# A change to a kernel

A Trainium2 kernel in Tile. Each change is traced through the code before it is run; then its result is given, and at the end why.

## The inputs

From the reference program:

~~~python
D_MODEL = 1024
BATCH = 1
SEQ = 1024
DEPTH = 1
D_FF = 2816
SSM_WIDTH = 512
SSM_GROUP = 16
SSM_GROUPS = SSM_WIDTH // SSM_GROUP
SSM_STATE = 64
DT_MIN = 1e-3
DT_MAX = 1e-1
ATT_HEADS = 8
ATT_HEAD_DIM = 64
ATT_WIDTH = ATT_HEADS * ATT_HEAD_DIM
GRID_W = 64
WIN_H = 8
WIN_W = 16
IN_COLS = SSM_WIDTH + 3 * ATT_WIDTH + 2 * D_MODEL
SPLITS = (SSM_WIDTH,
          SSM_WIDTH + ATT_WIDTH,
          SSM_WIDTH + 2 * ATT_WIDTH,
          SSM_WIDTH + 3 * ATT_WIDTH,
          SSM_WIDTH + 3 * ATT_WIDTH + D_MODEL)
EPS = 1e-6
NEG_INF = -1e30
kernel_name = "hybrid_s5_natten_macaron_encoder"
~~~

The reference program's inputs, by name, type and shape:

~~~text
x: float32 [1, 1024, 1024]
ffn1_norm: float32 [1, 1024]
ffn1_w_gate: float32 [1, 1024, 2816]
ffn1_w_up: float32 [1, 1024, 2816]
ffn1_w_down: float32 [1, 2816, 1024]
mix_norm: float32 [1, 1024]
w_in: float32 [1, 1024, 4096]
ssm_a_re_fwd: float32 [1, 32, 64]
ssm_a_im_fwd: float32 [1, 32, 64]
ssm_log_dt_fwd: float32 [1, 32]
ssm_b_re_fwd: float32 [1, 32, 64, 16]
ssm_b_im_fwd: float32 [1, 32, 64, 16]
ssm_c_re_fwd: float32 [1, 32, 16, 64]
ssm_c_im_fwd: float32 [1, 32, 16, 64]
ssm_a_re_bwd: float32 [1, 32, 64]
ssm_a_im_bwd: float32 [1, 32, 64]
ssm_log_dt_bwd: float32 [1, 32]
ssm_b_re_bwd: float32 [1, 32, 64, 16]
ssm_b_im_bwd: float32 [1, 32, 64, 16]
ssm_c_re_bwd: float32 [1, 32, 16, 64]
ssm_c_im_bwd: float32 [1, 32, 16, 64]
ssm_d: float32 [1, 512]
ssm_w_glu: float32 [1, 512, 512]
ssm_b_glu: float32 [1, 512]
att_rpb: float32 [1, 8, 15, 31]
w_branch_ssm: float32 [1, 512, 1024]
w_branch_att: float32 [1, 512, 1024]
w_out: float32 [1, 1024, 1024]
ffn2_norm: float32 [1, 1024]
ffn2_w_gate: float32 [1, 1024, 2816]
ffn2_w_up: float32 [1, 1024, 2816]
ffn2_w_down: float32 [1, 2816, 1024]
final_norm: float32 [1024]
~~~

## The kernel

This version passes the check below. Parts that the changes do not touch are left out, as marked.

~~~python
import itertools
import math
import concourse.bass as bass
import concourse.tile as tile
from concourse import mybir
F32 = mybir.dt.float32
F32R = mybir.dt.float32r
I32 = mybir.dt.int32
AF = mybir.ActivationFunctionType
ALU = mybir.AluOpType
PSUM = bass.MemoryType.PSUM
DRAM = bass.MemoryType.DRAM
P = 128
KD = 8
NT = 1024
HALF = 512
# ... lines 17 to 22 left out
NG = 32
NB = 16
# ... lines 25 to 36 left out
class Weights:
# ... lines 38 to 40 left out
        self.units, self.split, self.at = [], 0, 0
# ... lines 42 to 79 left out
    def blocks(self, p):
        st = self.pairs[p]
        if "S" in st:
            return
        i = st["raw"]
        self.load(i + 2)
        x, y = self.tiles[i], self.tiles[i + 1]
        a11, a12, a21, a22 = x[:, :HALF], x[:, HALF:], y[:, :HALF], y[:, HALF:]
        s3, s2, s4 = (self.spool.tile([P, HALF], F32, tag="ws4", name="ws", bufs=6) for _ in range(3))
        m = lambda o, u, v: lambda: self.nc.vector.tensor_tensor(out=o, in0=u, in1=v, op=ALU.add)
        self.steps += [m(s3, a11, a21), m(s2, s3, a22), m(a21, a21, a22), m(s4, a12, s2)]
        st["S"] = {1: a11, 6: s2, 2: a12, 7: s3, 5: a21, 4: a22, 3: s4}
        st["left"] = {0: {1, 2}, 1: {4, 5}}
# ... lines 93 to 146 left out
    def prepare(self, upto):
        while self.split < min(upto, len(self.units)):
            self.prepare_one()
# ... lines 150 to 155 left out
    def next(self, ahead=2):
        if ahead is not None:
            self.prepare(self.at + 1 + ahead)
        got = self.parts.pop(self.at)
        self.at += 1
        return got
class Body:
    def __init__(self, nc, tc, a, out):
        self.nc, self.tc, self.a, self.out = nc, tc, a, out
    def mm(self, out, lhsT, rhs, start=True, stop=True, go_on=False):
        self.nc.tensor.matmul(out, lhsT, rhs, start=start, stop=stop, skip_group_check=go_on)
    def bank(self, name="ps"):
        return self.psum.tile([P, HALF], F32, tag="ps", name=name, bufs=8)
# ... lines 169 to 171 left out
    def square_add(self, st, h, eng=None, sl=WHOLE):
# ... lines 173 to 189 left out
    def rstd(self, st, half, then=None, n=HALF, keep=True, at=0):
        nc = self.nc
        ps, m = self.bank(), n // P
        for t in range(m):
            self.mm(ps[:, 2 * t : 2 * t + 2], st["acc"][:, at + t * P : at + t * P + P], self.ones[:, 0:2])
        new = lambda x: self.const.tile([P, 8], F32, tag=x, name=x, bufs=2)
        y = self.rt[half] = new("rt")
        self.rsqrt(y[:, : 2 * m], ps[:, : 2 * m], new("rtt")[:, : 2 * m], new("rtm")[:, : 2 * m])
# ... lines 198 to 203 left out
        def spread():
            ps = self.bank()
            self.mm(ps[:, :n], self.ones, diag[:, :n])
            if keep:
                self.rs[half] = self.const.tile([P, HALF], F32, tag="rs", name="rs", bufs=2)
                nc.scalar.copy(self.rs[half][:, :n], ps[:, :n])
            if then:
                then(self.rs[half] if keep else ps)
        self.defer(1, spread)
    def enter(self, h, k, half, gcol, u, pool, tag):
# ... lines 214 to 216 left out
        lo = pool.tile([P, HALF], F32R, tag=tag, name="ul", bufs=n)
        g = self.vecs[:, gcol + k : gcol + k + 1]
        nc.scalar.activation(out=hi, in_=h[k][half], func=AF.Copy, scale=g)
        nc.vector.scalar_tensor_tensor(
            out=lo, in0=h[k][half], scalar=g, in1=hi.bitcast(F32), op0=ALU.mult, op1=ALU.subtract
# ... lines 222 to 233 left out
    def split(self, hi, lo, x):
        self.nc.scalar.copy(hi, x)
        self.nc.vector.tensor_tensor(out=lo, in0=x, in1=hi.bitcast(F32), op=ALU.subtract)
    def normed(self, h, gcol, u, place):
        nc = self.nc
        sts, order = [{}, {}], [[], []]
        def parts(d, half):
            self.enter(h, d, half, gcol, u, *place[half])
# ... lines 242 to 250 left out
    def passes(self, banks, w, cols, xh, xl, ks, halves=(0, 1), first=True, last=True):
        wh, wl = w
        n = len(ks)
        for part, xs in ((wh, (xh, xl)), (wl, (xh,))):
            for i, k in enumerate(ks):
                for j, x in enumerate(xs):
                    for half in halves:
                        st = first and part is wh and i == 0 and j == 0
                        sp = last and part is wl and i == n - 1
                        self.mm(banks[half], part[:, cols(i)], x[k][half], st, sp)
# ... lines 261 to 286 left out
    def scale(self, x, k, half, gcol, rs):
# ... lines 288 to 291 left out
    def combine(self, x, gcol=None):
# ... lines 293 to 296 left out
        less = lambda o, u, v: nc.vector.scalar_tensor_tensor(
            out=o, in0=u, scalar=-1.0, in1=v, op0=ALU.mult, op1=ALU.subtract
        )
        f = {2: [], 3: []}
        small = lambda: self.tmp.tile([P, HALF], F32, tag="act", name="tf", bufs=ACT)
        def part(q, j, src, big):
            T.setdefault(q, ([], []))
            pool, tag, n = (self.big, "b", None) if j < big else (self.tmp, "act", ACT)
# ... lines 305 to 308 left out
        def parts(q, src, big):
            for j in range(4):
                part(q, j, src, big)
        def ahead():
            for j in range(4):
                f[3].append(small())
                f[2].append(small())
                m(f[3][j], b22[j], b12[j], ALU.subtract)
                less(f[2][j], f[3][j], b11[j])
        g = lambda k: self.vecs[:, gcol + k : gcol + k + 1]
        def pre(j):
            gh, d = (self.big.tile([P, HALF], F32, tag="b", name="tf") for _ in (0, 1))
            nc.scalar.activation(out=gh, in_=b12[j], func=AF.Copy, scale=g(j))
            nc.vector.scalar_tensor_tensor(out=d, in0=b22[j], scalar=g(j + 4), in1=gh, op0=ALU.mult, op1=ALU.subtract)
            b12[j] = gh
            f[3].append(d)
        def ahead_scaled(rs):
            for j in range(4):
                f[2].append(small())
# ... lines 328 to 332 left out
            for j in range(4):
                self.scale(x, j + 4, 1, gcol, rs)
        def diff(o, u, v):
            for j in range(4):
                m(o[j], u[j], v[j], ALU.subtract)
# ... lines 338 to 351 left out
    def activated(self, f, t, u, v):
        to = lambda q, x: self.nc.sync.dma_start(out=self.tq[q - 1, f // 2], in_=x)
        def sum_to(q, o, x, y, sign=1.0):
            def go():
                self.nc.vector.scalar_tensor_tensor(
                    out=o, in0=x, scalar=sign, in1=y, op0=ALU.mult, op1=ALU.subtract
                ) if sign < 0 else self.nc.vector.tensor_tensor(out=o, in0=x, in1=y, op=ALU.subtract)
# ... lines 359 to 371 left out
    def work(self, n=1):
        for _ in range(min(n, len(self.todo))):
            self.todo.pop(0)()
    def gate_up_plain(self, f, uh, ul, after):
        W = self.W
        col = lambda i: slice(i * P, i * P + P)
        wg, wu = W.next(1), W.next(1)
        got = []
        for half in (0, 1):
# ... lines 381 to 398 left out
    def gate_up(self, plain, after):
        nc, W = self.nc, self.W
        fs = range(plain, NF)
        order = [(f, q) for q in FIRST for f in fs[:2]] + [(f, q) for f in fs[2:] for q in THEN]
        st = {f: {} for f in fs}
        bank_of = {1: "a", 2: "a", 6: "b", 7: "b", 4: "b", 5: "c", 3: "c"}
        add = lambda o, u, v: nc.vector.tensor_tensor(out=o, in0=u, in1=v, op=ALU.add)
        new = lambda n: self.tmp.tile([P, HALF], F32, tag="act", name=n, bufs=ACT)
        for n, (f, q) in enumerate(order):
            s = st[f]
            wh, wl = W.next(None)
# ... lines 410 to 415 left out
            for j in range(4):
                c = slice(j * P, j * P + P)
                self.mm(ps, wh[:, c], xh[j], first and j == 0, False, go_on)
                self.mm(ps, wh[:, c], xl[j], False, False, go_on)
            for j in range(4):
                c = slice(j * P, j * P + P)
                self.mm(ps, wl[:, c], xh[j], False, j == 3, go_on)
            if q == 1:
                s["t"] = new("t")
                nc.scalar.copy(s["t"], ps)
            elif q == 6:
                s["u"] = new("u")
                add(s["u"], s["t"], ps)
            elif q == 7:
                s["v"] = new("v")
                add(s["v"], s["t"], ps)
            elif q == 5:
                add(s["v"], s["v"], ps)
                nc.scalar.activation(out=s["v"], in_=s["v"], func=AF.Silu, scale=-1.0)
            elif q == 4:
                add(s["t"], s["t"], ps)
                nc.scalar.activation(out=s["t"], in_=s["t"], func=AF.Silu, scale=-1.0)
# ... lines 438 to 468 left out
    def down_split(self, n):
        raw, parts = self.early
        if n < 7 * NP and n not in parts:
            hi, lo = (self.tmp.tile([P, HALF], F32R, tag="act", name="ap", bufs=ACT) for _ in (0, 1))
            self.split(hi, lo, raw.pop(n))
            parts[n] = (hi, lo)
    def feed_down(self, h, src, done, spans):
        nc, W = self.nc, self.W
        parts = self.early[1]
        loads = [(k, half) for ks, half in ((range(4), 1), (range(4, KD), 0), (range(4, KD), 1), (range(4), 0)) for k in ks]
        def load():
            if loads:
                k, half = loads.pop(0)
                nc.sync.dma_start(out=h[k][half], in_=src[k][:, hs(half)])
        blocks = {
# ... lines 484 to 487 left out
        def product(w, x, i, bank, sl, first, last, go_on):
            (wh, wl), (xh, xl) = w, x
            c = slice(i * P, i * P + P)
            o = bank[:, sl]
            self.mm(o, wh[:, c], xh[:, sl], first, False, go_on)
            self.mm(o, wh[:, c], xl[:, sl], False, False, go_on)
            self.mm(o, wl[:, c], xh[:, sl], False, last, go_on)
        def add(i, row, half, bank, ends, sl=WHOLE):
# ... lines 496 to 500 left out
        at = 0
        for q in THEN:
# ... lines 503 to 507 left out
            for p in range(NP - TAIL * (q == 3)):
                for n in range(at + 1, at + 5):
                    self.down_load(n)
                w = W.next(3)
                x = parts.pop(at)
                for i in range(4):
                    product(w, x, i, mine[i], WHOLE, first and p == 0, p == NP - 1, not first)
                for n in (at + 1, at + 2):
# ... lines 516 to 519 left out
                at += 1
            if q != 3:
                work(NF)
                into, ends = blocks[q]
# ... lines 524 to 526 left out
        last = range(at, at + TAIL)
        units = [W.next(1 if n == at + TAIL - 1 else 2) for n in last]
# ... lines 529 to 533 left out
        for j, sl in enumerate(spans):
            for i in range(4):
                for n in last:
                    product(units[n - at], parts[n], i, mine[i], sl, False, n == last[-1], True)
                while ended:
                    add(*ended.pop(0))
# ... lines 540 to 542 left out
        while ended:
            add(*ended.pop(0))
        work(NF)
    def ssm_params(self, pool, keep):
# ... lines 547 to 551 left out
        def new():
            count[0] += 1
            return pool.tile([P, NG], F32, tag="sp", name=f"sp{count[0]}", bufs=14)
        def tt(x, y, op, out=None):
            out = new() if out is None else out
            nc.vector.tensor_tensor(out=out, in0=x, in1=y, op=op)
            return out
        def ts(x, s1, op0, s2=None, op1=None, out=None):
            out = new() if out is None else out
# ... lines 561 to 565 left out
        def stt(x, s, y, op0, op1, out=None):
            out = new() if out is None else out
# ... lines 568 to 570 left out
        def nearest(x, scale):
            n = ts(x, scale, ALU.mult, MAGIC, ALU.add)
            return ts(n, MAGIC, ALU.subtract, out=n)
# ... lines 574 to 589 left out
        def sincos(x):
# ... lines 591 to 612 left out
            tt(eb, ec, ALU.subtract, out=eb)
            tt(q, q, ALU.mult, out=q)
            ts(q, 4.0, ALU.is_equal, out=q)
            tt(ea, q, ALU.subtract, out=ea)
# ... lines 617 to 621 left out
            tt(c, s, ALU.subtract, out=c)
# ... lines 623 to 627 left out
        sn, cs = sincos(zi)
        yield
        L = pool.tile([P, 2, 9, NG], F32, name="lpow")
        def cmul(o, x, y, n):
            t = pool.tile([P, 4, NG], F32, tag="sc", name="sc", bufs=2)
            u = pool.tile([P, 4, NG], F32, tag="sc", name="sc", bufs=2)
            t, u = t[:, :n], u[:, :n]
            tt(x[0], y[0], ALU.mult, out=t)
            tt(x[1], y[1], ALU.mult, out=u)
            tt(t, u, ALU.subtract, out=o[0])
            tt(x[0], y[1], ALU.mult, out=t)
            tt(x[1], y[0], ALU.mult, out=u)
            tt(t, u, ALU.add, out=o[1])
        def lam(k, n=1):
            return (L[:, 0, k : k + n, :], L[:, 1, k : k + n, :])
        def wide(k, n):
            return tuple(x.to_broadcast([P, n, NG]) for x in lam(k))
        nc.vector.memset(L[:, 0, 0, :], 1.0)
        nc.vector.memset(L[:, 1, 0, :], 0.0)
        tt(mag, cs, ALU.mult, out=L[:, 0, 1, :])
        tt(mag, sn, ALU.mult, out=L[:, 1, 1, :])
# ... lines 649 to 654 stand in the diff
        tt(den, t, ALU.add, out=den)
        nc.vector.reciprocal(t, den)
        nr, ni = ts(L[:, 0, 1, :], 1.0, ALU.subtract), L[:, 1, 1, :]
        self.f = keep.tile([P, 2, NG], F32, name="sf")
        u, v = tt(nr, are, ALU.mult), tt(ni, aim, ALU.mult)
        tt(u, v, ALU.add, out=u)
        tt(u, t, ALU.mult, out=self.f[:, 0, :])
        tt(ni, are, ALU.mult, out=u)
        tt(nr, aim, ALU.mult, out=v)
        tt(u, v, ALU.subtract, out=u)
        tt(u, t, ALU.mult, out=self.f[:, 1, :])
        yield
        self.rho = keep.tile([P, NG], F32, name="rho")
        tt(mag, mag, ALU.mult, out=mag)
        tt(mag, mag, ALU.mult, out=mag)
        tt(mag, mag, ALU.mult, out=self.rho)
        self.cosines = keep.tile([P, 7, NG], F32, name="cosines")
        self.sines = keep.tile([P, 7, 2, NG], F32, name="sines")
        for i in range(9):
            t, u = tt(cs, cs, ALU.mult), tt(sn, sn, ALU.mult)
            v = tt(cs, sn, ALU.mult)
            if i > 1:
                cs, sn = self.cosines[:, i - 2], self.sines[:, i - 2, 1]
            tt(t, u, ALU.subtract, out=cs)
# ... lines 679 to 712 stand in the diff
        )
        nc.sync.dma_start(out=self.k0s[q], in_=o)
# ... lines 715 to 763 stand in the diff
            power = lambda c: w[:, c, b].rearrange("p c g s -> p (c g) s").unsqueeze(3).to_broadcast(sh)
            row = lambda v: v.rearrange("p c g k -> p (c g) k").unsqueeze(2).to_broadcast(sh)
            m = lambda o, x, y, op: self.nc.vector.tensor_tensor(out=o, in0=x, in1=y, op=op)
            m(f(o), power(0), row(x), ALU.mult)
            m(f(t), power(1), row(y), ALU.mult)
            flat = lambda v: v.rearrange("p c g s k -> p (c g s k)")
            m(flat(o), flat(o), flat(t), ALU.add)
# ... lines 771 to 790 stand in the diff
        for c in (0, 1):
            for g in (0, 1):
                o = (2 * c + g) * P
                nc.tensor.transpose(ps[:, o : o + P], st["le"][:, c, g].rearrange("p s c -> p (s c)"), self.ident)
        let = pool.tile([P, 2, 2, P], F32, tag="let", name="let", bufs=2)
        nc.scalar.copy(let.rearrange("p a b c -> p (a b c)"), ps)
        st["let"] = let
        ps = self.bank()[0:32, 0 : 2 * P]
        for g in (0, 1):
            for c in (0, 1):
                self.mm(
                    ps[:, g * P : g * P + P],
                    st["pad"][:, c, g].rearrange("p d c -> p (d c)"),
                    st["lo"][:, c, g].rearrange("p t c -> p (t c)"),
                    c == 0,
# ... lines 806 to 808 left out
        nc.scalar.copy(o.rearrange("p g c -> p (g c)"), ps)
# ... lines 810 to 812 left out
    def ssm_loads(self, b):
        nc, pool, st = self.nc, self.ssm, self.ss[b]
        st["m"] = pool.tile([P, 2, P], F32, tag="mm", name="sm", bufs=3)
# ... lines 816 to 822 left out
    def ssm_enter(self, b):
        nc, pool, st = self.nc, self.ssm, self.ss[b]
        ps = self.bank().rearrange("p (c g j) -> p c g j", c=2, g=2)
        for c in (0, 1):
            for g in (0, 1):
                self.mm(ps[:, c, g], st["let"][:, c, g], st["u"][:, g])
        e = pool.tile([P, 2, 2, P], F32, tag="ev", name="ev", bufs=1)
        nc.scalar.copy(e[0:64], ps[0:64])
        nc.scalar.copy(e[64:128].rearrange("p c g j -> p (c g) j"), ps[64:128].rearrange("p c g j -> p (c g) j")[:, :, ::-1])
        st["e"] = e
    def rotate(self, x, st):
        nc, pool = self.nc, self.ssm
        tab, gs = st["tab"]
        c = tab[:, 0, gs, :].rearrange("p g j -> p (g j)")
        s = tab[:, 1, gs, :].rearrange("p g j -> p (g j)")
        ta = pool.tile([P, 2, 2 * P], F32, tag="ta", name="ta", bufs=1)
        tb = pool.tile([P, 2, 2 * P], F32, tag="tb", name="tb", bufs=1)
        xx = x.rearrange("p c g j -> p c (g j)")
        nc.vector.tensor_tensor(out=ta, in0=xx, in1=c.unsqueeze(1).to_broadcast([P, 2, 2 * P]), op=ALU.mult)
        nc.vector.tensor_tensor(out=tb, in0=xx, in1=s.unsqueeze(1).to_broadcast([P, 2, 2 * P]), op=ALU.mult)
        return ta, tb
    def ssm_scan(self, b):
        nc, pool, st = self.nc, self.ssm, self.ss[b]
        ta, tb = self.rotate(st["e"], st)
# ... lines 847 to 849 left out
        nc.vector.tensor_tensor(out=f(w[:, 0]), in0=ta[:, 0], in1=tb[:, 1], op=ALU.add)
        nc.vector.tensor_tensor(out=f(w[:, 1]), in0=ta[:, 1], in1=tb[:, 0], op=ALU.subtract)
        for c in (0, 1):
            for g in (0, 1):
                r = self.rho[:, 2 * b + g : 2 * b + g + 1].to_broadcast([P, P])
# ... lines 855 to 857 left out
        ta, tb = self.rotate(w, st)
# ... lines 859 to 861 left out
        ta, tb = f(ta), f(tb)
        for c, op in ((0, ALU.subtract), (1, ALU.add)):
            nc.vector.tensor_tensor(out=ta[:, c], in0=ta[:, c], in1=tb[:, 1 - c], op=op)
        f = lambda x: x.rearrange("p c g j -> p (c g) j")
        s2, x2 = f(s), f(ta)
        nc.scalar.copy(s2[0:64, :, 1:P], x2[0:64, :, 0 : P - 1])
        nc.scalar.copy(s2[64:128, :, P - 2 :: -1], x2[64:128, :, 0 : P - 1])
        st["s"] = s
    def ssm_leave(self, b):
        nc, pool, st = self.nc, self.ssm, self.ss.pop(b)
        ps = self.bank()[:, 0 : 2 * P]
        for g in (0, 1):
            o = ps[:, g * P : g * P + P]
            self.mm(o, st["m"][:, g], st["u"][:, g], True, False)
            for c in (0, 1):
                self.mm(o, st["lo"][:, c, g].rearrange("p t c -> p (t c)"), st["s"][:, c, g], False, c == 1)
        y = pool.tile([P, 2, P], F32, tag="sy", name="sy", bufs=1)
        nc.scalar.copy(y.rearrange("p g j -> p (g j)"), ps)
        for g in (0, 1):
            o = (2 * b + g) * 16
            nc.scalar.dma_start(out=self.ys[o : o + 16].rearrange("c (t j) -> t c j", t=8), in_=y[:, g])
# ... lines 883 to 891 stand in the diff
            if 0 <= n - 3 < NB:
                self.ssm_enter(n - 3)
            yield
            scan = self.ssm_scan(n - 3) if 0 <= n - 3 < NB else iter(())
            next(scan, None)
            yield
            if 0 <= n - 4 < NB:
                self.ssm_leave(n - 4)
            yield
            next(scan, None)
            yield
            next(scan, None)
# ... lines 904 to 919 stand in the diff
            yield
    def plan_mix(self, W):
        a = self.a
        for i in range(4):
            W.plan(a["w_in"][i])
        for i in range(16, 32):
            W.plan(a["w_in"][i])
        for i in range(8):
            W.plan(a["w_v"][i % 4])
        for hp in range(4):
            W.plan(a["w_in"][4 + hp])
            W.plan(a["w_in"][8 + hp])
        for i in range(4):
            W.plan(a["w_glu"][i])
        for i in range(8):
# ... lines 935 to 937 left out
    def ssm_inputs(self, u, pool, side):
        nc, W = self.nc, self.W
        col = lambda i: slice(i * P, i * P + P)
# ... lines 941 to 953 left out
                    nc.sync.dma_start(
                        out=self.zs[4 * c + b].rearrange("(s c) g j -> g c s j", s=8)[g],
                        in_=z[o : o + 16].rearrange("p (s j) -> p s j", s=8),
                    )
        for c in range(4):
            w = W.next()
            banks = {}
            for halves in ((0,), (1,)) if c == 0 else ((0, 1),):
                banks.update({half: self.bank() for half in halves})
                ks = [*range(4, KD), *range(4)]
                self.run(self.passes(banks, w, lambda i: col(ks[i]), *u, ks, halves))
                self.poke()
            waiting.append((c, banks))
            if c:
                while self.later:
# ... lines 969 to 974 stand in the diff
        for c in range(16):
            w = W.next()
            banks = [self.bank(), self.bank()]
            yield from self.passes(banks, w, lambda i: slice(i * P, i * P + P), *u, range(KD))
            for half in (0, 1):
                g = self.ssm.tile([P, HALF], F32, tag="g", name="g", bufs=2)
                nc.scalar.copy(g, banks[half])
                nc.sync.dma_start(out=self.gs[c, :, hs(half)], in_=g)
    def values(self, u, V):
        nc, W = self.nc, self.W
        for half in (0, 1):
            banks = [self.bank() for _ in range(4)]
            for q in range(4):
                wh, wl = W.next()
                for part, xs in ((wh, u), (wl, u[:1])):
                    for i in (0, 1):
                        k = 2 * q + i
                        for j, x in enumerate(xs):
                            for t in range(4):
                                self.mm(
# ... lines 995 to 998 left out
            for t in range(4):
                v = self.big.tile([P, HALF], F32, tag="b", name="V")
                nc.scalar.activation(out=v, in_=banks[t], func=AF.Copy, scale=self.rt[half][:, 2 * t : 2 * t + 1])
                V.append(v)
    def heads(self, u):
        nc, W = self.nc, self.W
        box = {}
        def queries_keys(hp, own, stage):
            got = []
            for which in (0, 1):
                w = W.next()
                banks = [self.bank(), self.bank()]
                if hp == 3 and which:
                    for k in range(KD):
                        yield from self.passes(
                            banks, w, lambda i: slice(k * P, k * P + P), *u, [k], (0, 1), k == 0, k == KD - 1
                        )
                else:
                    yield from self.passes(banks, w, lambda i: slice(i * P, i * P + P), *u, range(KD))
                place = (self.big, "b", None) if own else (self.mix, "qk", 8)
                new = lambda: place[0].tile([P, HALF], F32R, tag=place[1], name="qk", bufs=place[2])
                hi, lo = ([new(), new()] for _ in (0, 1))
                scale = 1.0 if which else -0.125
                for half in (0, 1):
                    t = stage.tile([P, HALF], F32, tag="st", name="qt", bufs=4)
                    nc.vector.tensor_tensor(out=t, in0=banks[half], in1=self.rs[half], op=ALU.mult)
                    nc.scalar.activation(out=hi[half], in_=t, func=AF.Copy, scale=scale)
                    nc.vector.scalar_tensor_tensor(
                        out=lo[half], in0=t, scalar=scale, in1=hi[half].bitcast(F32), op0=ALU.mult, op1=ALU.subtract
# ... lines 1028 to 1031 left out
    def attend(self, V, queries_keys, box, y, s, at):
        nc, pool = self.nc, self.mix
        bm = self.bm
        def fill(n):
            for _ in range(n):
                if next(filler, "end") == "end" and not jobs and not loaded:
                    next(ahead, None)
        def window(c):
            return max(c - 1, 0), min(c + 1, 7)
        def scores(hp, c):
# ... lines 1042 to 1044 left out
            q = slice((c % 4) * P, (c % 4) * P + P)
            for half in (0, 1):
                a, b = max(lo, 4 * half), min(hi, 4 * half + 3)
                kk = slice((a - 4 * half) * P, (b - 4 * half + 1) * P)
                for i, (x, y) in enumerate(((qh, kh), (ql, kh), (qh, kl)) if a <= b else ()):
                    for e in (0, 1):
                        r = slice(64 * e, 64 * e + 64)
                        self.mm(ps[e][:, (a - lo) * P : (b - lo + 1) * P], x[c // 4][r, q], y[half][r, kk], i == 0, i == 2)
            return ps
        def soften(h, c, ps):
# ... lines 1055 to 1060 left out
            nc.vector.tensor_tensor_reduce(
                out=s[:, :n], in0=ps[:, :n], in1=t[:, f0 : f0 + n], scale=1.0, scalar=3.0e38,
                op0=ALU.add, op1=ALU.min, accum_out=sm[:, 0:1],
            )
            nc.scalar.activation(
                out=s[:, :n], in_=s[:, :n], func=AF.Exp, bias=sm[:, 0:1], scale=-1.0, accum_out=sm[:, 1:2]
# ... lines 1067 to 1075 left out
        def turn(c, s):
# ... lines 1077 to 1082 left out
            nc.scalar.copy(pt[:, : n * P], ps[:, : n * P])
            return pt
        out = {}
        def values(hp, c, pt):
# ... lines 1087 to 1091 left out
            for i in range(lo, hi + 1):
                for e in (0, 1):
                    o = ps[64 * e : 64 * e + 64, (c % 4) * P : (c % 4) * P + P]
                    d = slice((2 * hp + e) * 64, (2 * hp + e) * 64 + 64)
                    self.mm(o, V[i][:, d], pt[e][:, (i - lo) * P : (i - lo + 1) * P], i == lo, i == hi)
# ... lines 1097 to 1100 left out
            elif c % 4 == 3:
                hi, lo = (self.big.tile([P, HALF], F32R, tag="b", name="at") for _ in (0, 1))
                self.split(hi, lo, ps)
                at[0][3][half], at[1][3][half] = hi, lo
        items = [(hp, c) for hp in range(4) for c in range(8)]
        jobs = [(y, self.sd, i, half, 0.5) for i in range(4) for half in (0, 1)]
        jobs += [(at, self.ya, i, half, 1.0) for i in range(3) for half in (0, 1)]
        stage, loaded = {}, []
        end = len(items)
# ... lines 1110 to 1113 left out
        ahead = self.merge_ahead(at)
        fill(FILL[0])
        for n in range(end + 3):
# ... lines 1117 to 1127 left out
            for _ in range(2 * (n >= end)):
                next(ending, None)
# ... lines 1130 to 1133 left out
            if 0 <= n - 3 < end:
                values(*items[n - 3], stage.pop(n - 3))
            if n > FETCH:
                while loaded:
                    self.fetched(loaded.pop(0))
            for _ in range(RATE[min(max(n - FETCH, 0), len(RATE) - 1)]):
                if jobs and (len(jobs) > 6 or n > GLU + 4 and len(jobs) > 2 or n >= LATE):
                    loaded.append(self.fetch(jobs.pop(0), pool))
        self.run(ahead)
        self.run(ending)
    def bias(self, h):
# ... lines 1145 to 1149 left out
        for i in (0, 1):
# ... lines 1151 to 1154 left out
            nc.gpsimd.tensor_tensor(out=t, in0=self.mask[:, i, :], in1=raw[:, ::-1], op=ALU.subtract)
# ... lines 1156 to 1161 left out
    def gelu(self):
# ... lines 1163 to 1167 left out
        for n in range(9):
# ... lines 1169 to 1179 left out
            if n:
                i, j = (n - 1) // 2, (n - 1) % 2
                q, yj = qs.pop(n - 1), ys[i][:, hs(j)]
                nc.scalar.activation(out=q, in_=q, func=AF.Tanh, scale=math.sqrt(2.0 / math.pi))
                for half in (0, 1):
                    fv = fs[i][half].rearrange("p (c t r) -> p c t r", c=4, t=8)
                    c = slice(4 * half, 4 * half + 4)
# ... lines 1187 to 1194 left out
    def glu(self, y, held):
        nc, W = self.nc, self.W
        for d in range(4):
            w = W.next()
            banks = [self.bank(), self.bank()]
            yield from self.passes(banks, w, lambda i: slice(i * P, i * P + P), *y, range(4))
            for half in (0, 1):
                g = self.big.tile([P, HALF], F32, tag="b", name="gy")
# ... lines 1203 to 1206 left out
        for d, half, _ in held:
            t = self.big.tile([P, HALF], F32, tag="b", name="gt")
# ... lines 1209 to 1211 left out
    def glu_end(self, y, held, s):
# ... lines 1213 to 1223 left out
        for i, (d, half, g) in enumerate(held):
            sigmoid(i + 2)
            times(i + 1)
            hi, lo = (self.big.tile([P, HALF], F32R, tag="b", name="sp") for _ in (0, 1))
# ... lines 1228 to 1231 left out
        t = pool.tile([P, HALF], F32, tag="st", name="ft", bufs=4)
        self.nc.sync.dma_start(out=t, in_=job[1][job[2], :, hs(job[3])])
        return job, t
    def fetched(self, got):
        (out, _, i, half, scale), t = got
        nc = self.nc
        hi, lo = (self.big.tile([P, HALF], F32R, tag="b", name="fp") for _ in (0, 1))
        nc.scalar.activation(out=hi, in_=t, func=AF.Copy, scale=scale)
        nc.vector.scalar_tensor_tensor(
            out=lo, in0=t, scalar=scale, in1=hi.bitcast(F32), op0=ALU.mult, op1=ALU.subtract
        )
        out[0][i][half], out[1][i][half] = hi, lo
    def merge_ahead(self, a):
        W = self.W
        ahead, ba = self.ahead = [W.next(), W.next(1)], {}
        for d in (0, 1):
            banks = [self.bank(), self.bank()]
            col = lambda i: slice((4 + i) * P, (5 + i) * P)
# ... lines 1250 to 1252 left out
    def merge(self, s, a):
        nc, W = self.nc, self.W
        mh, ml, g, bs, ended = [], [], {}, {}, []
        def load():
            if loads:
                d, half = loads.pop(0)
                ready.append((d, half))
                for i in (0, 1):
                    t = self.tmp.tile([P, HALF], F32, tag="act", name="gl", bufs=ACT) if d else self.big.tile(
# ... lines 1262 to 1264 left out
                    nc.sync.dma_start(out=t, in_=self.gs[8 * i + d, :, hs(half)])
# ... lines 1266 to 1273 left out
        def product(x, w, o, half, ks=range(4), ps=None):
            banks = {half: ps or self.bank()}
            col = lambda i: slice((o + ks[i]) * P, (o + ks[i]) * P + P)
# ... lines 1277 to 1282 left out
        for _ in range(4):
            scaled(ready[0])
            sigmoid(ready.pop(0))
        ahead, ba = self.ahead
        for d in (0, 1):
            for half in (0, 1):
                bs[d, half] = product(s, ahead[d], 0, half)
        W.prepare(W.at + 2)
        for d in range(KD):
            w = ahead.pop(0) if ahead else W.next()
            pool, tag, n = (self.big, "b", None) if d < 4 else (self.tmp, "act", ACT)
            hi, lo = ([pool.tile([P, HALF], F32R, tag=tag, name="m", bufs=n) for _ in (0, 1)] for _ in (0, 1))
            for half in (0, 1):
                x, y = g.pop((d, 0, half)), g.pop((d, 1, half))
                ps = bs.pop((d, half)) if d < 2 else product(s, w, 0, half)
                nc.vector.tensor_tensor(out=x, in0=x, in1=ps, op=ALU.mult)
                ps = product(a, w, 4, half, (3,), ba.pop((d, half))) if d < 2 else product(a, w, 4, half)
                nc.vector.tensor_tensor(out=y, in0=y, in1=ps, op=ALU.mult)
                nc.gpsimd.tensor_tensor(out=x, in0=x, in1=y, op=ALU.add)
                while ended:
                    self.split(*ended.pop(0))
                ended.append((hi[half], lo[half], x))
                if d and ready:
                    scaled(ready[0])
                    sigmoid(ready.pop(0))
# ... lines 1308 to 1311 left out
        self.split(*ended.pop(0))
        return mh, ml
    def project(self, m, h, done):
        nc, W = self.nc, self.W
        for half in (0, 1):
            for d in range(KD):
                w = W.next()
                ps = {half: self.bank()}
                self.run(self.passes(ps, w, lambda i: slice(i * P, i * P + P), *m, range(KD), (half,)))
# ... lines 1321 to 1323 left out
    def build(self):
        nc, tc, a = self.nc, self.tc, self.a
        pool = lambda name, bufs=1, **kw: tc.tile_pool(name=name, bufs=bufs, **kw)
        with pool("const") as const, pool("w", 3) as wp, pool("big", 48) as big, pool("dram", space=DRAM) as dram, pool(
            "psum", 8, space=PSUM
        ) as psum, tc.manual_schedule():
            self.const, self.big, self.psum = const, big, psum
            self.later, self.todo, self.rs, self.rt = [], [], {}, {}
            self.W = W = Weights(nc, wp)
            scratch = lambda name, shape: dram.tile(shape, F32, name=name)
            self.zs = scratch("zs", [NB, P, 2, P])
# ... lines 1335 to 1337 left out
            self.gs = scratch("gs", [16, P, NT])
# ... lines 1339 to 1363 left out
            with pool("ffn1", 2) as self.tmp:
# ... lines 1365 to 1375 left out
                for k in range(KD):
                    self.enter(h, k, 0, G1, u, big, "b")
                    if k < 2:
                        W.prepare(k + 1)
                    square(k, 0)
                add_up(0)
                for k in range(KD):
                    self.enter(h, k, 1, G1, u, big, "b")
                for k in range(KD):
                    square(k, 1)
                W.prepare(4)
# ... lines 1387 to 1389 left out
                def after1(n):
# ... lines 1391 to 1394 left out
                    if n == KD:
                        W.prepare(6)
                        self.evac_plain(*held.pop(0))
                        self.evac_plain(*held.pop(0))
                def after2(n):
                    if n == 4:
                        self.evac_plain(*held.pop(0))
                        self.evac_plain(*held.pop(0))
# ... lines 1403 to 1408 left out
                for half in (0, 1):
                    for k in range(KD):
                        nc.scalar.activation(
                            out=h[k][half], in_=h[k][half], func=AF.Copy, scale=self.vecs[:, G1 + k : G1 + k + 1]
# ... lines 1413 to 1423 left out
                self.feed(steps, 3, {0: lambda: self.evac_plain(*held.pop(0)), 3: lambda: self.evac_plain(*held.pop(0))})
                h2 = [self.pair(F32, "h") for _ in range(KD)]
                mix_done = self.normed(h2, GM, um, ((big, "b"), (big, "b")))
# ... lines 1427 to 1444 left out
            yp, s, at = (([[None, None] for _ in range(4)], [[None, None] for _ in range(4)]) for _ in (0, 1, 2))
# ... lines 1446 to 1462 left out
            with pool("ffn2", 2) as self.tmp:
# ... lines 1464 to 1492 left out
                def finish(at, rs):
                    half, sl = spans[at]
                    n = sl.stop - sl.start
                    def leave(k):
# ... lines 1497 to 1505 left out
                        eng = nc.scalar if at == last and k % 2 else nc.sync
# ... lines 1507 to 1512 left out
                def done2(d, half, sl):
                    t = h[d][half][:, sl]
                    at = spans.index((half, sl)) if (half, sl) in spans else None
# ... lines 1516 to 1530 left out
def layout(inputs):
# ... lines 1532 to 1559 left out
    bs = [both(n).transpose(1, 0, 2) for n in ("ssm_b_re", "ssm_b_im")]
    cs = [
# ... lines 1562 to 1565 left out
    flat = np.zeros((8, 520), r.dtype)
# ... lines 1567 to 1594 left out
~~~

## The check

Each version is built for the chip and then run in the instruction-level simulator with its race detector on. The run must end, and the outputs must be finite and agree with the reference within bounds. A version can fail by a data race, a semaphore race, a deadlock, NaN or inf, wrong values, a read of memory that it has not written, or a refusal by the build. The simulator fills memory that was never written with NaN and refuses most reads of bytes that still belong to an earlier tile. Tile gives a tile its slot at its first write; tiles of one tag take their slots in the order in which the code first writes them, while other ready work may be reordered; a deadlock over slots is found when the kernel is built.

## Change 1, to the kernel above

~~~diff
--- before.py
+++ after.py
@@ -649,6 +649,15 @@
         cmul(lam(2), lam(1), lam(1), 1)
         cmul(lam(3, 2), lam(1, 2), wide(2, 2), 2)
         cmul(lam(5, 4), lam(1, 4), wide(4, 4), 4)
+        self.PW, self.PO = (keep.tile([P, 2, NB, 2, 2, 8], F32, name=n) for n in ("pw", "po"))
+        for c in (0, 1):
+            for i in (0, 1):
+                for copy, o, x, y in (
+                    (nc.scalar.copy, self.PW, L[0:64, c, 0:8, :], L[64:128, c, 7::-1, :]),
+                    (nc.gpsimd.tensor_copy, self.PO, L[0:64, c, 1:9, :], L[64:128, c, 8:0:-1, :]),
+                ):
+                    for half, z in ((slice(0, 64), x), (slice(64, 128), y)):
+                        copy(o[half, c, :, i], z.rearrange("p s (b g) -> p b g s", g=2))
         yield
         den = tt(are, are, ALU.mult)
         t = tt(aim, aim, ALU.mult)
@@ -679,34 +688,39 @@
             ts(v, 2.0, ALU.mult, out=sn)
             if i > 1:
                 nc.scalar.activation(out=self.sines[:, i - 2, 0], in_=sn, func=AF.Copy, scale=-1.0)
-        self.PW, self.PO = (keep.tile([P, 2, NB, 2, 2, 8], F32, name=n) for n in ("pw", "po"))
-        for c in (0, 1):
-            for i in (0, 1):
-                for o, x, y in (
-                    (self.PW, L[0:64, c, 0:8, :], L[64:128, c, 7::-1, :]),
-                    (self.PO, L[0:64, c, 1:9, :], L[64:128, c, 8:0:-1, :]),
-                ):
-                    for half, z in ((slice(0, 64), x), (slice(64, 128), y)):
-                        nc.scalar.copy(o[half, c, :, i], z.rearrange("p s (b g) -> p b g s", g=2))
         yield
-    def ssm_k0(self, q):
+    def ssm_quad(self, q):
         nc, pool = self.nc, self.ssm
         gs = slice(8 * q, 8 * q + 8)
-        bc = pool.tile([P, 8, 64], F32, name="k0bc", bufs=1)
+        bc = pool.tile([P, 8, 64], F32, name="bc", bufs=1)
         nc.sync.dma_start(out=bc, in_=self.a["ssm_bc"][:, gs, :])
         yield
-        bb = pool.tile([P, 4, P], F32, name="k0bb", bufs=1)
-        t = pool.tile([P, P], F32, name="k0t", bufs=1)
-        v = lambda x: x.rearrange("p (g c) -> p g c", g=8)
-        self.bbar(v(bb[:, 0]), v(bb[:, 1]), bc, gs, v(t), nc.gpsimd)
-        nc.gpsimd.tensor_copy(v(bb[:, 2]), bc[:, :, 32:48])
-        nc.gpsimd.tensor_scalar(
-            out=v(bb[:, 3]), in0=bc[:, :, 48:64], scalar1=-1.0, scalar2=0.0, op0=ALU.mult, op1=ALU.add
-        )
+        bs, cs = (pool.tile([P, 4, 3, 2, 16], F32, tag=n, name=n, bufs=2) for n in ("bs", "cs"))
+        pad = pool.tile([P, 4, 2, 2, 2, 16], F32, name="pad", bufs=2)
+        t = pool.tile([P, 4, 2, 16], F32, name="bt", bufs=1)
+        m = lambda o, x, y, op: nc.vector.tensor_tensor(out=o, in0=x, in1=y, op=op)
+        blocks = lambda x: x.rearrange("p (b g) k -> p b g k", g=2)
+        fr, fi = (blocks(self.f[:, c, gs].unsqueeze(2).to_broadcast([P, 8, 16])) for c in (0, 1))
+        br, bi, cr, ci = (blocks(bc[:, :, 16 * i : 16 * i + 16]) for i in range(4))
+        nc.gpsimd.memset(pad, 0.0)
+        for o, x, y, op in ((bs[:, :, 1], br, bi, ALU.subtract), (bs[:, :, 2], bi, br, ALU.add)):
+            m(o, x, fr, ALU.mult)
+            m(t, y, fi, ALU.mult)
+            m(o, o, t, op)
+        for o, x, sign in ((bs[:, :, 0], bs[:, :, 2], -1.0), (cs[:, :, 0], cr, 1.0), (cs[:, :, 1], ci, -1.0), (cs[:, :, 2], cr, -1.0)):
+            nc.scalar.activation(out=o, in_=x, func=AF.Copy, scale=sign)
+        for d in (0, 1):
+            s = slice(64 * d, 64 * d + 64)
+            for c in (0, 1):
+                nc.scalar.copy(pad[s, :, c, :, d, :], bs[s, :, 1 + c])
+        flat = pool.tile([P, 2, 4, 32], F32, name="flat", bufs=1)
+        for c in (0, 1):
+            nc.scalar.copy(flat[:, c], bs[:, :, 1 + c].rearrange("p b g k -> p b (g k)"))
+        self.quads[q] = (bs, cs, pad)
         yield
         ps = self.bank()[:, :P]
-        self.mm(ps, bb[:, 0], bb[:, 2], True, False)
-        self.mm(ps, bb[:, 1], bb[:, 3], False, True)
+        for c in (0, 1):
+            self.mm(ps, flat[:, c].rearrange("p b k -> p (b k)"), cs[:, :, c], c == 0, c == 1)
         o = pool.tile([P, P], F32, name="k0o", bufs=1)
         nc.vector.scalar_tensor_tensor(
             out=o, in0=self.ident, scalar=self.vecs[:, DS + q : DS + q + 1], in1=ps, op0=ALU.mult, op1=ALU.add
@@ -715,49 +729,15 @@
         src = bass.AP(tensor=self.k0s.tensor, offset=self.k0s.offset + q * P * P, ap=[[16 * P + 16, 8], [P, 16], [1, 16]])
         nc.sync.dma_start(out=self.rows[gs, :, 112:128], in_=src)
         yield
-    def bbar(self, ore, oim, bc, gs, t, eng):
-        n = bc.shape[1]
-        fr = self.f[:, 0, gs].unsqueeze(2).to_broadcast([P, n, 16])
-        fi = self.f[:, 1, gs].unsqueeze(2).to_broadcast([P, n, 16])
-        br, bi = bc[:, :, 0:16], bc[:, :, 16:32]
-        m = lambda o, x, y, op: eng.tensor_tensor(out=o, in0=x, in1=y, op=op)
-        m(ore, br, fr, ALU.mult)
-        m(t, bi, fi, ALU.mult)
-        m(ore, ore, t, ALU.subtract)
-        m(oim, bi, fr, ALU.mult)
-        m(t, br, fi, ALU.mult)
-        m(oim, oim, t, ALU.add)
-    def load_bc(self, b):
-        self.bc = self.ssm.tile([P, 2, 64], F32, tag="bc", name="bc", bufs=2)
-        self.nc.sync.dma_start(out=self.bc, in_=self.a["ssm_bc"][:, 2 * b : 2 * b + 2, :])
-    def ssm_prep(self, b):
-        nc, pool, st = self.nc, self.ssm, {}
-        gs = slice(2 * b, 2 * b + 2)
-        bc = self.bc
-        if b + 1 < NB:
-            self.load_bc(b + 1)
-        pad = pool.tile([P, 2, 2, 2, 16], F32, tag="pad", name="pad", bufs=2)
-        bb, bi, cc, ci = (pool.tile([P, 2, 2, 16], F32, tag=n, name=n, bufs=1) for n in ("bb", "bi", "cc", "ci"))
-        t = pool.tile([P, 2, 16], F32, tag="bt", name="bt", bufs=1)
-        self.bbar(bb[:, 0], bb[:, 1], bc, gs, t, nc.gpsimd)
-        nc.gpsimd.memset(pad, 0.0)
-        for d in (0, 1):
-            s = slice(64 * d, 64 * d + 64)
-            nc.gpsimd.tensor_copy(pad[s, :, :, d, :], bb[s])
-        nc.scalar.activation(out=bi[:, 0], in_=bb[:, 1], func=AF.Copy, scale=-1.0)
-        nc.scalar.copy(bi[:, 1], bb[:, 0])
-        re, im = bc[:, :, 32:48], bc[:, :, 48:64]
-        nc.scalar.copy(cc[:, 0], re)
-        for o, x in ((cc[:, 1], im), (ci[:, 0], im), (ci[:, 1], re)):
-            nc.scalar.activation(out=o, in_=x, func=AF.Copy, scale=-1.0)
-        st.update(pad=pad, small=(bb, bi, cc, ci))
-        self.ss[b] = st
     def ssm_wide(self, b):
-        pool, st = self.ssm, self.ss[b]
-        bb, bi, cc, ci = st.pop("small")
+        pool, st = self.ssm, self.ss.setdefault(b, {})
+        bs, cs, pad = self.quads[b // 4]
+        bb, bi, cc, ci = bs[:, b % 4, 1:3], bs[:, b % 4, 0:2], cs[:, b % 4, 0:2], cs[:, b % 4, 1:3]
+        st["pad"] = pad[:, b % 4]
         sh = [P, 4, 8, 16]
-        st["le"] = pool.tile([P, 2, 2, 8, 16], F32, tag="le", name="le", bufs=1)
-        st["lo"] = pool.tile([P, 2, 2, 8, 16], F32, tag="lo", name="lo", bufs=4)
+        place = lambda n: self.big.tile([P, HALF], F32, tag="b", name=n).rearrange("p (c g s k) -> p c g s k", c=2, g=2, s=8)
+        st["le"] = place("le")
+        st["lo"] = place("lo")
         for o, w, x, y in ((st["le"], self.PW, bb, bi), (st["lo"], self.PO, cc, ci)):
             t = pool.tile([P, 2, 2, 8, 16], F32, tag="lt", name="lt", bufs=1)
             f = lambda v: v.rearrange("p c g s k -> p (c g) s k")
@@ -771,20 +751,20 @@
     def ssm_table(self, b):
         nc, pool, st = self.nc, self.ssm, self.ss[b]
         m = lambda o, x, y, op: nc.vector.tensor_tensor(out=o, in0=x, in1=y, op=op)
-        if b % 2 == 0:
-            tab = self.tab = pool.tile([P, 2, 4, P], F32, tag="tab", name="tab", bufs=1)
+        if b % 4 == 0:
+            tab = self.tab = pool.tile([P, 2, 8, P], F32, tag="tab", name="tab", bufs=1)
             nc.vector.memset(tab[:, 0, :, 0], 1.0)
             nc.vector.memset(tab[:, 1, :, 0], 0.0)
-            g4 = slice(2 * b, 2 * b + 4)
+            gs = slice(2 * b, 2 * b + 8)
             for i in range(7):
                 n = 1 << i
-                sh = [P, 2, 4, n]
+                sh = [P, 2, 8, n]
                 old, new = tab[:, :, :, 0:n], tab[:, :, :, n : 2 * n]
-                y = pool.tile([P, 2, 4, 64], F32, tag="tb", name="ty", bufs=1)[:, :, :, 0:n]
-                m(new, old, self.cosines[:, i, g4].unsqueeze(1).unsqueeze(3).to_broadcast(sh), ALU.mult)
-                m(y, old[:, ::-1], self.sines[:, i, :, g4].unsqueeze(3).to_broadcast(sh), ALU.mult)
+                y = pool.tile([P, 2, 8, 64], F32, tag="ty", name="ty", bufs=1)[:, :, :, 0:n]
+                m(new, old, self.cosines[:, i, gs].unsqueeze(1).unsqueeze(3).to_broadcast(sh), ALU.mult)
+                m(y, old[:, ::-1], self.sines[:, i, :, gs].unsqueeze(3).to_broadcast(sh), ALU.mult)
                 m(new, new, y, ALU.add)
-        st["tab"] = (self.tab, slice(2 * (b % 2), 2 * (b % 2) + 2))
+        st["tab"] = (self.tab, slice(2 * (b % 4), 2 * (b % 4) + 2))
     def ssm_operands(self, b):
         nc, pool, st = self.nc, self.ssm, self.ss[b]
         ps = self.bank()
@@ -883,9 +863,9 @@
     def ssm_steps(self):
         self.sx = self.ssm.tile([P, 2, 2, P], F32, name="sx", bufs=1)
         self.nc.vector.memset(self.sx, 0.0)
-        self.load_bc(0)
-        k0 = [self.ssm_k0(q) for q in range(4)]
-        next(k0[0])
+        self.quads = {}
+        quad = [self.ssm_quad(q) for q in range(4)]
+        next(quad[0])
         for n in range(NB + 4):
             if 0 <= n - 2 < NB:
                 self.ssm_loads(n - 2)
@@ -904,16 +884,14 @@
             if 0 <= n - 1 < NB:
                 self.ssm_operands(n - 1)
             if n == 1 or (n % 4 == 0 and 0 < n < NB):
-                next(k0[n // 4])
+                next(quad[n // 4])
             yield
-            if n < NB:
-                self.ssm_prep(n)
             if 0 <= n - 2 < NB:
                 self.ssm_table(n - 2)
             if n % 4 == 2 and n // 4 < 3:
-                next(k0[n // 4 + 1])
+                next(quad[n // 4 + 1])
             if n == 0 or (n % 4 == 3 and n // 4 < 3):
-                next(k0[(n + 1) // 4])
+                next(quad[(n + 1) // 4])
             yield
             if n < NB:
                 self.ssm_wide(n)
@@ -969,6 +947,8 @@
                     self.poke()
                 while waiting:
                     leave(*waiting.pop(0))
+            else:
+                W.prepare(W.at + 3)
             side()
     def gates(self, u):
         nc, W = self.nc, self.W
~~~

### Trace

1. The hunks in diff order.
- `ssm_params`: allocation and filling of `self.PW` and `self.PO` move from after the nine-trip angle loop to just after the last `cmul`. PO's copies move to `nc.gpsimd.tensor_copy`.
- `ssm_k0(q)` becomes `ssm_quad(q)`: `bc` [P,8,64], `bs`/`cs` [P,4,3,2,16] with two slots, `pad` [P,4,2,2,2,16] with two slots, `bt`, `flat`, and one PSUM bank.
- `bbar`, `load_bc` and `ssm_prep` are removed. `ssm_wide` reads `self.quads[b // 4]`, and `le`/`lo` move to `self.big` tag `b`.
- `ssm_table`: the table covers four blocks, [P,2,8,P], with scratch under its own tag `ty`.
- `ssm_steps`: renames, and the calls to `load_bc(0)` and `ssm_prep(n)` go.
- `ssm_inputs`: at c = 0, `W.prepare(W.at + 3)` is added before `side()`.

2. Are all powers present at the moved copies? `L` has indices 0 to 8. The memsets give 0, the two `tt` give 1, `cmul(lam(2)...)` gives 2, `lam(3, 2)` gives 3 and 4, and `lam(5, 4)` gives 5 to 8. The slices `0:8`, `7::-1`, `1:9` and `8:0:-1` have eight entries each, all written above. No printed line rewrites `L` later: the angle loop writes `cosines`, `sines` and `sp` tiles. The copy loop's shapes are those of the removed loop.

3. Is PO's copy legal on its new engine? Source and destination are SBUF, fp32, with 64 partitions starting at 0 or 64 and equal on both sides. The output is [16,2,8]; the input is the same with step -32 in the last dim. Each Q7 core handles its own 16 partitions, so nothing crosses cores inside one copy. The GPSIMD page of the Trainium skill bars only PSUM. Producers on VectorE and consumers in `ssm_wide` are separate engines, and Tile places those waits from the tile accesses. `copy` as a loop variable shadows nothing printed in that function.

4. Values in `ssm_quad`. For `bs[:, :, 1]`: x = br, y = bi, giving br·fr − bi·fi, the old `ore`. For `bs[:, :, 2]`: bi·fr + br·fi, the old `oim`. `bs[:, :, 0]` is −im. Old `bb` = (re, im) is `1:3`; old `bi` = (−im, re) is `0:2`. Old `cc` = (cr, −ci) is `cs 0:2`; old `ci` = (−ci, −cr) is `cs 1:3`, with index 1 = −ci and 2 = −cr. All four agree in order and sign.

5. Shapes there. `br` is [P,8,16] split to [P,4,2,16]; `bs[:, :, 1]` is [P,4,2,16] with steps 96, 16, 1; `fr` has steps 2, 1, 0. Three free dims are also what `m(f(o), power(0), row(x), ALU.mult)` carries, with [4,8,16] and a zero step. `pad[s, :, c, :, d, :]` is [64,4,2,16], as is `bs[s, :, 1 + c]`. Block b's `pad[:, b % 4]` is [P,2,2,2,16] in order c, g, d, k, the former layout, so `"p d c -> p (d c)"` in `ssm_operands` still holds. The memset of all 512 elements precedes the four copies and overlaps them, so Tile orders ACT after Pool; the unused halves stay zero.

6. The K0 product. Old: bb0ᵀ·cr + bb1ᵀ·(−ci). New c = 0: `flat[:, 0]` = re with `cs[:, :, 0]` = cr, start. New c = 1: im with −ci, stop. Same sum. The stationary operand is contiguous [P,128] because `flat` packs 4 × 32. The moving operand is [P,4,2,16], 128 columns in steps 96, 16, 1, against a [P,128] output. Does the shape difference matter? Element counts agree and the walk order b, g, k equals the old (g c) order. An operand is a start and step/count pairs per the SBUF page, so hardware can express it; whether the builder compares dims rather than counts is not printed. This remains a small risk.

7. Trips of the quad generators (three yields: load, compute, K0). `next(quad[0])` loads. n = 0: compute 0, then `ssm_wide(0)` reads `quads[0]`. n = 1: K0 of 0. n = 2: load 1. n = 3: compute 1 into the second slots, then `ssm_wide(3)` still takes `quads[0]`. n = 4: K0 of 1; `ssm_operands(3)` reads pad 0; `ssm_wide(4)` uses quad 1. n = 7: compute 2 reuses quad 0's slots, last read at n = 3 (`bs`, `cs`) and n = 4 (`pad`). n = 11: compute 3 reuses quad 1's, last read at n = 8. n = 12: K0 of 3 and `ssm_wide(12)`. Every single-slot tile (`bc`, `bt`, `flat`, `k0o`) has its readers emitted before the next first write. No slot cycle.

8. Rows in DRAM: K0 of q stores rows at n = 1, 4, 8, 12, while `ssm_loads(n - 2)` for block 4q falls at n = 2, 6, 10, 14. The order of these trips is unchanged.

9. `self.ss` entries: `ssm_prep` used to create them. Now `setdefault(b, {})` in `ssm_wide(b)` at n = b creates them. `ssm_operands(b)` comes at n = b + 1, loads and table at b + 2. `st["pad"]` is set in `ssm_wide`. The key `small` is gone along with its only printed reader.

10. Table trips. b = 0 at n = 2 builds groups 0 to 7; b = 4 at n = 6 takes groups 8 to 15; b = 12 takes 24 to 31, inside NG = 32. At i = 6, n = 64: new is 64:128 and `ty` is 64 wide, both full. The table has one slot: the last reader of the first table is `ssm_scan(3)` at n = 6, whose three `next(scan, None)` precede `ssm_table(4)` in that trip. `ssm_scan(4)` comes at n = 7. Block 3 takes groups 6:8 of its tile, and `self.tab` still names that tile for b = 1, 2, 3. Closed by the order inside `ssm_steps`.

11. `le`/`lo` in `self.big`. The view [P,512] as c2 g2 s8 k16 is exact, and all 512 elements are written before the transpose or matmul reads them. `lo` lives from n = b to `ssm_leave(b)` at n = b + 4, which precedes `ssm_wide(n)`: four live. `le` is read by `ssm_operands(b)` at b + 1 before the next `ssm_wide`: one live. Five slots of 48. The `um` parts hold 8 × 2 × 2 = 32, making 37; with eight `V` tiles, 45. Own query/key tiles would add 8, giving 53, if they were made while SSM blocks are open. Lines 1427 to 1462, which place `ssm_steps` against `values` and `heads`, are left out. `gates` itself uses `self.ssm` for `g`. The printed lines show no overflow.

12. Space in the ssm pool. Removed: 2 + 2 + 0.5 + 1 + 1 + 1 + 0.125 + 2 + 8 + 4 = 21.6 KiB. Added: 2 + 3 + 3 + 4 + 0.5 + 1 + 8 + 4 = 25.5 KiB. Growth is about 3.9 KiB per partition; the total cannot be formed.

13. `W.prepare(W.at + 3)`. `next()` for unit k prepares below k + 3 and then sets `at` = k + 1; the new call prepares below k + 4. The next trip's `W.next()` would ask for k + 4 as well, so this only hoists unit k + 3 ahead of `side()`. A slot of unit k is free once its matmuls end, and both halves' `self.run(...)` were emitted above. No wait on later work arises.

14. Weighing. Arithmetic, indices, slot turns and first writes all agree. What remains is `big` occupancy in unprinted lines (a deadlock if five tiles do not fit), the multi-dim moving operand, and 3.9 KiB. The riskiest new access is `lo` in tag `b`, closed as far as printed by `ssm_leave(n - 4)` standing before `ssm_wide(n)`. The forecast is a pass.

Verdict before the run: it passes the check (chance of passing: 73 in 100).

### Result

The version passed the check.

## Why change 1 passed

A near version was refused by the build:

~~~text
AssertionError: matmul: the stationary operand (lhsT) lowers to [[384, 128], [96, 4], [1, 32]], which must be a [K, M] pattern with exactly one free dimension (got 3 dims including the partition dim); slice or rearrange lhsT so its free dims merge (the compiler back end: "RHS AP can only have one free dimension")
  line 1418, in build: if n % PACE == 0 and not LEAD[0] < n < LEAD[1] and next(g, "end") == "end":
  line 883, in ssm_steps: next(quad[n // 4])
  line 720, in ssm_quad: self.mm(ps, bs[:, :, 1 + c], cs[:, :, c], c == 0, c == 1)
  line 166, in mm: self.nc.tensor.matmul(out, lhsT, rhs, start=start, stop=stop, skip_group_check=go_on)
~~~

From that version to this one:

~~~diff
--- before.py
+++ after.py
@@ -714,9 +714,12 @@
             for c in (0, 1):
                 nc.scalar.copy(pad[s, :, c, :, d, :], bs[s, :, 1 + c])
+        flat = pool.tile([P, 2, 4, 32], F32, name="flat", bufs=1)
+        for c in (0, 1):
+            nc.scalar.copy(flat[:, c], bs[:, :, 1 + c].rearrange("p b g k -> p b (g k)"))
         self.quads[q] = (bs, cs, pad)
         yield
         ps = self.bank()[:, :P]
         for c in (0, 1):
-            self.mm(ps, bs[:, :, 1 + c], cs[:, :, c], c == 0, c == 1)
+            self.mm(ps, flat[:, c].rearrange("p b k -> p (b k)"), cs[:, :, c], c == 0, c == 1)
         o = pool.tile([P, P], F32, name="k0o", bufs=1)
         nc.vector.scalar_tensor_tensor(
@@ -733,6 +736,7 @@
         st["pad"] = pad[:, b % 4]
         sh = [P, 4, 8, 16]
-        st["le"] = pool.tile([P, 2, 2, 8, 16], F32, tag="le", name="le", bufs=1)
-        st["lo"] = pool.tile([P, 2, 2, 8, 16], F32, tag="lo", name="lo", bufs=4)
+        place = lambda n: self.big.tile([P, HALF], F32, tag="b", name=n).rearrange("p (c g s k) -> p c g s k", c=2, g=2, s=8)
+        st["le"] = place("le")
+        st["lo"] = place("lo")
         for o, w, x, y in ((st["le"], self.PW, bb, bi), (st["lo"], self.PO, cc, ci)):
             t = pool.tile([P, 2, 2, 8, 16], F32, tag="lt", name="lt", bufs=1)
~~~

The change could most easily break in the K0 product of `ssm_quad`. Both operands come from tiles that keep three 32-element planes per block, so plane `1 + c` of `bs` has four runs of 32 elements, 96 apart.

The near version passed `bs[:, :, 1 + c]` as the stationary operand, and the build refused it as `[[384, 128], [96, 4], [1, 32]]`. The deciding rule comes from the message: lhsT must be a [K, M] pattern "with exactly one free dimension". The Trainium skill's SBUF page allows several steps in an operand.

In the passing version, `nc.scalar.copy(flat[:, c], bs[:, :, 1 + c].rearrange("p b g k -> p b (g k)"))` packs the plane. `flat[:, c].rearrange("p b k -> p (b k)")` is then one run of 4 × 32 = 128 elements. The moving operand `cs[:, :, c]` keeps its 96-element step in both versions. The message's own words name only lhsT, though the compiler line that it quotes says "RHS AP"; the build accepted that moving operand here.

The values hold too: `flat` carries the real plane, then the imaginary plane, against `cr` and `-ci`, as before. It has one slot. Its fill for quad 1 at n = 3 follows quad 0's product at n = 1. The simulator pass does not settle a run on the chip.

The trace in hindsight. The forecast was right. Step 6 decided it, with "The stationary operand is contiguous [P,128] because `flat` packs 4 × 32", though it gave no rule and put its doubt on the moving operand. The pass settles that doubt: the stepped pattern and dimension count were accepted.

Step 3 is false in part. "the input is the same with step -32 in the last dim" holds only for the reversed sources on partitions 64 to 127; the sources `L[0:64, c, 1:9, :]` step +32.

Step 11 rested on left-out lines for where the steps run beside `values` and `heads`. The pass shows that the 48 slots of tag `b` sufficed. Step 12 could not form a total; its 25.5 − 21.625 = 3.875 KiB recounts correctly, and the build found room.

To carry over. When operands become slices of a larger interleaved tile, write out the step and count pairs of each matmul's lhsT: outside the DoubleRow perf modes they must merge into one free dimension, while the moving operand here could keep its step.
